# A change to a kernel

A Trainium2 kernel in raw Bass. Each change is traced through the code before it is run; then its result is given, and at the end why.

## The inputs

From the reference program:

~~~python
D_MODEL = 1024
BATCH = 1
SEQ = 1024
DEPTH = 1
CHUNK = 64
EPS = 1e-6
D_MIX = D_MODEL
CONV_K = 4
SSD_HEADS = 8
SSD_HEAD_DIM = 64
SSD_DIM = SSD_HEADS * SSD_HEAD_DIM
SSD_GROUPS = 2
SSD_STATE = 128
SSD_CONV_DIM = SSD_DIM + 2 * SSD_GROUPS * SSD_STATE
ATT_HEADS = 4
ATT_KV_HEADS = 2
ATT_HEAD_DIM = 64
ATT_DIM = ATT_HEADS * ATT_HEAD_DIM
ATT_KV_DIM = ATT_KV_HEADS * ATT_HEAD_DIM
WINDOW = 128
WIN_CHUNKS = WINDOW // CHUNK
GDN_HEADS = 4
GDN_HEAD_K = 64
GDN_HEAD_V = 64
GDN_KDIM = GDN_HEADS * GDN_HEAD_K
GDN_DIM = GDN_HEADS * GDN_HEAD_V
GDN_CONV_DIM = 2 * GDN_KDIM + GDN_DIM
FF = ((8 * D_MODEL // 3 + 255) // 256) * 256
IN_SIZES = (ATT_DIM, ATT_KV_DIM, ATT_KV_DIM,
            SSD_DIM, SSD_CONV_DIM, SSD_HEADS,
            GDN_CONV_DIM, GDN_DIM, GDN_HEADS, GDN_HEADS)
IN_COLS = sum(IN_SIZES)
GRID_W = 64
HEAD_DIM = 64
N_Q_HEADS = 8
N_KV_HEADS = 2
GQA_GROUP = N_Q_HEADS // N_KV_HEADS
ATTN_WIDTH = N_Q_HEADS * HEAD_DIM
Q_BLOCK = 128
CHUNK_2 = 128
def setup_inputs(seed=0):
    out = dict(first_inputs(seed))
    for name, value in second_inputs(seed + 1).items():
        if name != "x":
            out[name + "_2"] = value
    return out
def setup_inputs(seed=0):
    import zlib
    import numpy as np
    out = dict(_drawn_inputs(seed))
    spreads = {}
    factors = {'attn_sinks': 64.0,
     'ssd_conv_b': 5.304,
     'gdn_dt_bias': 33.688,
     'gdn_norm_w': 3.557,
     'norm_gain_2': 3.81,
     'q_gain_2': 8.0,
     'k_gain_2': 8.0,
     'ln_v_gain_2': 8.0,
     'ln_v_bias_2': 33.575,
     'b_spatial_2': 8.0,
     'b_merge_2': 8.0,
     'gdn_A_log': 8.0}
    for name, (base, spread) in spreads.items():
        noise = np.random.default_rng([zlib.crc32(name.encode()), seed]).standard_normal(out[name].shape)
        drawn = base * np.exp(spread * noise) if base else spread * noise
        out[name] = __import__('jax').numpy.asarray(drawn.astype(out[name].dtype))
    for name, factor in factors.items():
        out[name] = (out[name] * factor).astype(out[name].dtype)
    return out
~~~

## The kernel

This version passes the check below. Parts that the changes do not touch are left out, as marked.

~~~python
from contextlib import ExitStack
from itertools import islice
import numpy as np
import concourse.bass as bass
from concourse import mybir
F32 = mybir.dt.float32
F32R = mybir.dt.float32r
BF16 = mybir.dt.bfloat16
I32 = mybir.dt.int32
ALU = mybir.AluOpType
ACT = mybir.ActivationFunctionType
AX = mybir.AxisListType.X
P = 128
T = 1024
NT = T // P
# ... lines 16 to 25 left out
def consts_of_shapes():
    i = np.arange(P)
    ident = np.eye(P)
# ... lines 29 to 49 left out
def weight_units():
# ... lines 51 to 53 left out
        for s, kind in enumerate(kinds):
# ... lines 55 to 84 left out
    for _, _, _, _, parts, _ in DOWN:
        for p in PAIRS:
            ws.append(("ffn_w_down", None, p, parts))
# ... lines 88 to 93 left out
    for kind, j in [("v2", 0), ("ga", 0)] + [("vi", j) for j in range(4)] + [("ga", 1), ("u2", 0), ("u2", 1)]:
        second(kind, j)
    for kind, j in MERGED:
# ... lines 97 to 141 left out
def schedule(units):
    by = {u["kind"]: n for n, u in enumerate(units)}
# ... lines 144 to 147 left out
    def run(kinds, after=lambda kd: []):
        for kd in kinds:
            if kd not in begun:
                s.append(("unit", by[kd]))
            s.extend(sorted((x for d, x in late if d <= 0), key=lambda x: x[0] == "q2B"))
            late[:] = [(d - 1, x) for d, x in late if d > 0] + list(after(kd))
    def flush():
        s.extend([it for _, it in sorted(late, key=lambda x: x[0])])
        late.clear()
    s.append(("cols", 0))
# ... lines 158 to 178 left out
    def at(kind, c, lv=None):
# ... lines 180 to 206 left out
    begin([("q2", 4), ("q2", 0)],
          [],
          [("rows", (1, 1)), ("resid", (1, 1)), ("nsq", (2, 1)), ("norm", (2, 1)), ("load", 2)])
    run([("q2", j) for j in (4, 0, 1, 2, 3)], lambda kd: [(0, ("q2T", kd[1])), (1, ("q2B", kd[1]))])
# ... lines 211 to 229 stand in the diff
        run([("vi", j)], lambda kd: [(0, ("viT", kd[1]))])
    run([("ga", 1)])
    s.append(("ln", 0))
    run([("u2", 0), ("u2", 1)])
# ... lines 234 to 241 left out
    s.append(("sig", 0))
# ... lines 243 to 249 left out
    s.append(("splity", 7))
    s.append(("load", 4))
# ... lines 252 to 255 left out
def products_of(item):
    kind, a = item
    made = {"sa": ["bc0", "bc1"], "rk": ["kT", "qT"], "rj": ["kq0", "kq1"]}
    if kind in made:
# ... lines 260 to 266 left out
    return list(range({"cols": 1, "norm": 8, "mx": 8, "smT": 1, "acs": 1, "convT": 2, "zT": 2, "avT": 2, "q2T": 2, "q2B": 4, "v2T": 2, "viT": 2, "ln": 2, "a2x": 1, "a2v": 0 if kind != "a2v" or a[1] else 1, "a2o": 1,
                       "a2t": 1, "sp": 1, "c3": 1, "ly": 1, "uw": 1, "pa": 1, "sg": 1, "yo": 1, "yd": 1, "st": 1, "r1": 1, "r2": 1,
                       "ap": 2, "ao": 1}.get(kind, 0)))
def build_program(nc, a, out):
    ws, units = weight_units()
    unit_of = {u["kind"]: n for n, u in enumerate(units)}
    sched = schedule(units)
    made = [[x[1]] if x[0] == "unit" else [x[1][0]] if x[0] == "half" else [unit_of[x[1][0], x[1][1:3]]] if x[0] == "tk"
            else [x[1][0], x[1][0] + 1] for x in sched
# ... lines 276 to 285 stand in the diff
        if kind == "unit" or kind == "half" and j[1] == 0 or kind == "a2s":
            at_bank += at_bank % 2
            key, width = ("s", j) if kind == "a2s" else j if kind == "unit" else j[0], 2
        elif kind == "mul":
# ... lines 290 to 316 left out
        before = sorted({bank_last[b] for b in range(b0, b0 + width) if b in bank_last})
# ... lines 318 to 324 left out
    for x, it in enumerate(sched):
        kind, j = it
        if kind in ("unit", "half"):
# ... lines 328 to 338 left out
    for it in sched:
        kind, j = it
        if kind in ("unit", "half", "tk"):
# ... lines 342 to 344 left out
            if units[last_user[w]]["kind"] in EXTRA:
                job_of[w] = len(jobs)
                jobs.append(dict(key=w, slot=EXTRA[units[last_user[w]]["kind"]], user=last_user[w], freed=[]))
# ... lines 348 to 363 left out
        jobs.append(dict(key=key, slot=s0, user=user, freed=[jobs[x]["user"] for x in freed]))
# ... lines 365 to 368 left out
    for n, job in enumerate(jobs):
# ... lines 370 to 377 left out
    for it in sched:
        if it[0] == "tk" and it[1][2] < 3 and it == sched[place[unit_of[it[1][0], it[1][1:3]]]]:
            tok_count[unit_of[it[1][0], it[1][1:3]]] = len(tok_count) + 1
    quarter_jobs = [n for n, job in enumerate(jobs) if isinstance(job["key"], tuple)]
    hi_count_of = {n: x + 1 for x, n in enumerate(quarter_jobs)}
    def low_by(n):
        key = jobs[n]["key"]
        return "dve" if isinstance(key, tuple) and key[0] == "dm" and key[1] in (1, 2, 3, 5, 6) else "pool"
    def weight_op(n):
        key = jobs[n]["key"]
        return DOWN[key[1]][3] if key[0] == "dm" else (ADD, ADD, None, None, ADD, SUB, SUB)[MUL[key[1]]]
    def sum_maker(n):
        key = jobs[n]["key"]
# ... lines 391 to 394 left out
    for x, n in enumerate(y for y in quarter_jobs if weight_op(y) is not None):
        key, who = jobs[n]["key"], sum_maker(n)
# ... lines 397 to 401 left out
    for n in (ND * i + x for i in range(7) if DOWN[i][2] is not None for x in range(ND)):
        i, x = divmod(n, ND)
        sums_at.setdefault(ND * 4 + x if i == 5 else ND // 2 + 1 + x if i == 6 and x < 5 else n - 5, []).append(n)
# ... lines 405 to 409 left out
    for n, job in enumerate(jobs):
        at = max([at] + [place[k] for k in job["freed"]])
        if at < 0:
            first_jobs.append(n)
        else:
            jobs_at.setdefault(sched[at], []).append(n)
    stage_uses = {}
    for it in sched:
# ... lines 418 to 423 left out
    z_dram = nc.dram_tensor("z_spill", [T, 768], F32).ap()
    x1_dram = nc.dram_tensor("x1_spill", [T, D], F32).ap()
    x2_dram = nc.dram_tensor("x2_spill", [T, D], F32).ap()
    a_blocks = nc.dram_tensor("a_blocks", [NT, 4, 4, 32, 32], F32).ap()
    f_dram = nc.dram_tensor("f_spill", [16, P, 512], F32).ap()
    sig_dram = nc.dram_tensor("sig_spill", [STORED, P, 2 * T], F32).ap()
# ... lines 430 to 432 left out
    with ctx:
        def sem(name):
            return ctx.enter_context(nc.semaphore(name))
        def sbuf(name, shape, kb, dt=F32):
            return nc.alloc_sbuf_tensor_at(name, [P] + list(shape), dt, offset=SBUF_BASE + int(kb * 1024), align_bytes=8)
        hT = [sbuf("h_hi", [KD, T], 0, F32R), sbuf("h_lo", [KD, T], 32, F32R)]
# ... lines 439 to 444 left out
        ident = con[:, C_ID:C_ID + P]
# ... lines 446 to 455 left out
        sinkb = sbuf("sinkb", [4], 106.6875)
        ss = sbuf("ss", [NT], 106.75)
        rs = sbuf("rs", [NT], 106.8125)
        nv = sbuf("nv", [64], 106.875)
# ... lines 460 to 467 stand in the diff
        xin = sbuf("xin", [NT, D], 108)
        nsq = sbuf("nsq", [D], 176)
        BC = sbuf("BC", [4, T], 108)
        xs = sbuf("xs", [NT, 512], 124)
        Bt = sbuf("Bt", [NT, 256], 140)
        qkv = sbuf("qkv", [NT, 768], 148)
        aqT = sbuf("aqT", [2, T], 172)
        akT = sbuf("akT", [2, P + T], 180)
# ... lines 476 to 482 left out
        cin = sbuf("cin", [3 + T], 196)
        cacc = [sbuf(f"cacc{i}", [T], 200.5 + 4 * i) for i in range(2)]
# ... lines 485 to 531 left out
        f_at = {(p, m, t): sbuf(f"f{p}_{m}{t}", [512], f_home(p, m, t)[0]) for p in range(1, NF // 2) for m in range(2) for t in range(2)}
        f0 = sbuf("f0", [2, T], 156)
        f_at.update({(0, m, t): f0[:, m, 512 * t:512 * t + 512] for m in range(2) for t in range(2)})
        ring = [[sbuf(f"ring{i}_{k}", [512], (116, 120, 97, 101)[i] + 2 * k, F32R) for k in range(2)] for i in range(4)]
        sum_slots = [sbuf(f"fsum_early{n}", [512], 32 * (n % 2) + 4 * (n // 2)) for n in range(len(early_sums))]
        fsum = [sbuf(f"fsum{i}", [512], 212 + 2 * i) for i in range(2)]
        cmb = [[sbuf(f"cmb{q}_{i}", [4, 512], 108 + 16 * (1, 0, 2).index(q) + 8 * i, F32R) for i in range(2)] for q in range(3)]
        acc = sbuf("acc", [NT, D], 124)
        x1s = [sbuf("x1_first", [4, D], 188), sbuf("x1_second", [4, D], 172)]
        hfull = sbuf("hfull", [KD, T], 172)
        sg = [sbuf(f"sg{i}", [T], 204 + 4 * i) for i in range(2)]
        m1, m4, m3, ca = (sbuf(x, [512], 97 + 2 * i) for i, x in enumerate(("m1", "m4", "m3", "ca")))
# ... lines 544 to 551 left out
        aoT = sbuf("aoT", [4, T], 108)
        qp = sbuf("qp", [8, T], 124, F32R)
        kp = sbuf("kp", [2, 2, T], 156, F32R)
        vp = sbuf("vp", [NT, 2, P], 172, F32R)
        st2 = [sbuf(f"st2_{i}", [T], 180 + 4 * i) for i in range(2)]
        st2q = [sbuf(f"st2q_{i}", [T], 108 + 4 * i) for i in range(2)]
        tok = sbuf("tok", [NT, P], 188)
        sqs = sbuf("sqs", [NT, P], 180)
        rp1 = sbuf("rp1", [NT, P], 192)
        rope = sbuf("rope", [2, NT, P], 196)
        rp2 = sbuf("rp2", [NT, P], 204)
# ... lines 563 to 572 stand in the diff
        identr = sbuf("identr", [P], 105, F32R)
        vist = [sbuf(f"vist{i}", [T], 188 + 4 * i) for i in range(2)]
        wt = [sbuf("wt0", [512], 210), sbuf("wt1", [512], 220)]
        vv = sbuf("vv", [NT, 512], 172)
        vm = vv[:].rearrange("p c (i n) -> p c i n", i=4)
        uT = sbuf("uT", [4, T], 188)
        gaT0 = sbuf("gaT0", [T], 218.75)
        gaT1 = sbuf("gaT1", [T], 212)
# ... lines 581 to 585 left out
        quads = [sbuf(f"quad{i}", [2, T], (204, 172, 180, 212)[i]) for i in range(4)]
        quad_of = {kd: (n - 1) % 3 for n, kd in enumerate(MERGED) if n > 0}
        atT = [sbuf("at_hi", [4, T], 124, F32R), sbuf("at_lo", [4, T], 108, F32R)]
        gmT = [sbuf("gm_hi", [4, T], 140, F32R), sbuf("gm_lo", [4, T], 188, F32R)]
        yt = [sbuf(f"yt{i}", [T], 156 + 4 * i) for i in range(4)]
# ... lines 591 to 594 left out
        G = [ctx.enter_context(nc.psum_tensor(f"gemm{i}", [P, T], F32)) for i in range(2)]
# ... lines 596 to 606 left out
        N = {k: sem(k) for k in (
            "init_done", "masks_ready", "md_ready", "ss_ready", "diag_ready", "diag_scaled", "row_rs", "hi_ready", "conv_acc", "conv_act", "sm_abs", "sm_exp", "inv_done", "x_exp",
# ... lines 609 to 611 left out
            "ga_gated", "pt_used", "fold_ready", "tok_sq", "kx_ready", "ed_ready", "o_summed", "sq_ssd",
# ... lines 613 to 631 left out
        def unit_done(eng, n):
            kd = units[n]["kind"] if not isinstance(n, tuple) else (None,)
            if isinstance(n, tuple) and n[0] == "dm":
                _, i, x = n
# ... lines 636 to 645 left out
        def token_bank(name, h, c):
            return gemm_bank((name, h, c)) if c < 4 else S[prod[("tk", (name, h, 0, 1)), c - 4] % 4][:]
# ... lines 648 to 692 left out
        def scores_consumed(eng, h):
            gemm_consumed(eng, ("s", h))
# ... lines 695 to 733 left out
        def comb_low(eng, q, k):
            eng.wait_ge(N["comb_hi"], 4 * (1, 0, 2, 3, 4).index(q) + k + 1)
            _, _, _, x, dst = comb_of(q, k)
# ... lines 737 to 787 left out
        def side_product(eng, key):
            p = prod[key]
            eng.wait_ge(side_done[p % 4], p // 4 + 1)
            return S[p % 4]
        def side_consumed(eng, key):
            p = prod[key]
            eng.wait_ge(side_read[p % 4], p // 4 + 1)
        class Steps:
# ... lines 796 to 802 left out
            def frees(self, ins, key):
                p = prod[key]
                ins.then_inc(side_read[p % 4], 1)
                self.eng.wait_ge(side_read[p % 4], p // 4 + 1)
# ... lines 807 to 814 left out
            def frees_scores(self, ins, h):
                self.frees_gemm(ins, ("s", h))
        block = ctx.enter_context(nc.Block())
        def hslice(c):
            return slice(c * P, (c + 1) * P)
        def widen(ap, n):
            return ap.unsqueeze(2).to_broadcast([P, ap.shape[1], n])
        def h64(x):
            return x.rearrange("p (h d) -> p h d", d=64)
# ... lines 824 to 867 left out
        def _(sp):
# ... lines 869 to 924 left out
            for w in range(2, len(ws)):
# ... lines 926 to 948 left out
                if w in (down0 + 5, down0 + 12):
                    part = int(w == down0 + 12)
# ... lines 951 to 953 left out
                    for key, n in sorted(spilled.items(), key=lambda x: x[1]):
                        if n // 8 == part:
                            sp.dma_start(f_at[key][:], f_dram[n]).then_inc(f_in[part], 16)
# ... lines 957 to 959 left out
        def _(pool):
# ... lines 961 to 999 left out
            for it in sched:
# ... lines 1001 to 1006 left out
                if kind == "tk" and j[0] == "wo2" and j[2] == 3:
                    name, h, x, hf = j
                    part = slice(512 * h, 512 * h + 512)
# ... lines 1010 to 1084 left out
        def _(pe):
            mm, tr = nc.tensor.matmul, nc.tensor.transpose
# ... lines 1087 to 1091 left out
            def done(last, key):
                last.then_inc(side_done[prod[key] % 4], 1)
# ... lines 1094 to 1201 left out
            for it in sched:
# ... lines 1203 to 1329 left out
                elif kind in ("rk", "rj"):
                    c, z = j, j % 2
                    for key in products_of(it):
                        b = bank((it, key))
                        if key == "kT":
# ... lines 1335 to 1337 left out
                            for p in range(2):
                                tr(b[:, hslice(p)], qkv[:, c, 256 + p * P:256 + (p + 1) * P], ident)
                            for p in range(2):
                                last = tr(b[:, hslice(2 + p)], kb[z][:, hslice(p)], ident)
                        elif key == "qT":
                            for p in range(2):
                                last = tr(b[:, hslice(p)], qkv[:, c, hslice(p)], ident)
# ... lines 1345 to 1418 left out
                elif kind == "q2B":
                    pe.wait_ge(N["rope_done"], (j + 1) % 5 + 1)
                    for n in range(4):
                        b = bank((it, n))
                        for i in range(4):
                            last = tr(b[:, hslice(i)], rpd[:, 4 * (n % 2) + i, n // 2].rearrange("p a d -> p (a d)"), ident)
# ... lines 1425 to 1429 left out
                elif kind == "c3":
                    b = bank((it, 0))
                    (r1, t1), (r2, t2), _ = pair_of(3 + j // 4, j % 4)
# ... lines 1433 to 1436 left out
                elif kind == "a2s":
# ... lines 1438 to 1442 left out
                    banks_free(pe, ("s", j))
                    for s in range(2):
                        t = slice(s * 512, s * 512 + 512)
                        for part in range(2):
# ... lines 1447 to 1473 stand in the diff
                elif kind == "a2o":
                    side_consumed(pe, (("a2v", (j, 0)), 0))
# ... lines 1476 to 1486 stand in the diff
                    done(last, (it, 0))
                elif kind == "sp":
                    if j == 0:
                        pe.wait_ge(N["ln_done"], 1)
# ... lines 1491 to 1498 left out
        def _(act):
            step = Steps(act, act_step)
            af = nc.scalar.activation
            def tokens_copied(it, hf):
# ... lines 1503 to 1505 left out
                step.frees(af(tok_dest(it, hf), b[:].rearrange("p (c n) -> p c n", c=4), ACT.Copy), (it, hf))
# ... lines 1507 to 1510 left out
            def scaled_diag(stage, hf):
                act.wait_ge(N["row_rs"], 2 * stage + hf + 1)
                for c in range(4 * hf + 2, 4 * hf + 4):
                    step(af(diag[:, c, :], ident, ACT.Identity, scale=rs[:, c:c + 1]), "diag_scaled" if c % 2 else None)
            def squares(row, scratch, tiles, ready=lambda c: None):
                for c in tiles:
                    ready(c)
                    ins = af(scratch, row(c), ACT.Square, accum_out=ss[:, c:c + 1])
                    step(ins, "ss_ready" if c == tiles[-1] else None)
            def unit(n):
# ... lines 1521 to 1523 left out
                if kind == "conv":
# ... lines 1525 to 1530 left out
                    step(af(cin[:, 3:3 + T], g[:], ACT.Copy))
                    step.frees_gemm(af(buf[:], g[:], ACT.Identity, bias=cols[:, bcol:bcol + 1], scale=cols[:, wcol:wcol + 1]), n)
                    act.wait_ge(N["conv_acc"], j + 1)
                    step(af(BC[:, j - 4, :] if 4 <= j < 8 else buf[:], buf[:], ACT.Silu), "conv_act")
                elif kind == "sm":
# ... lines 1536 to 1538 left out
                    step.frees_gemm(af(buf[0:16, :], g[0:16, :], ACT.Copy), n)
                elif kind in ("z", "av", "q2", "v2", "vi"):
# ... lines 1541 to 1543 left out
                    f = {"z": ACT.Silu, "vi": ACT.Gelu_apprx_tanh}.get(kind, ACT.Copy)
                    step.frees_gemm(af(buf[:], g[:], f), n)
                elif kind == "aq":
                    gemm_product(act, n)
                    step.frees_gemm(af(aqT[:, j, :], g[:], ACT.Copy), n)
                elif kind == "ak":
                    gemm_product(act, n)
                    step(af(akT[0:64, 0, P:], g[0:64, :], ACT.Copy))
                    step.frees_gemm(af(akT[64:P, 1, P:], g[64:P, :], ACT.Copy), n)
# ... lines 1553 to 1559 left out
            def hi_of_quarter(n):
# ... lines 1561 to 1570 left out
                step(af(quarter(whi, slot), x, ACT.Copy), "w_quarter_hi")
            mul_before = [None]
            def block_hi(n):
# ... lines 1574 to 1581 left out
                x, y, _ = down_blocks(n)
# ... lines 1583 to 1593 left out
                step(af(ring[n % 4][0][:], x, ACT.Copy), "d_hi")
            def mul(j):
                n, i = j
                kind, before = units[n]["kind"][0], mul_before[0]
                def final(i):
                    m, t = mul_part((n, i))
                    count = 4 * pairs_before(n) + (2, 4, 5, 6).index(i) + 1
                    if units[n]["kind"] in MERGED:
# ... lines 1602 to 1604 left out
                        if kind in ("sga", "sgb"):
                            c = 88 + 8 * (kind == "sgb") + j + m
                            step(af(x, x, ACT.Sigmoid, bias=cols[:, c:c + 1]), "quad_ready")
# ... lines 1608 to 1620 left out
                if i in (0, 1, 3):
# ... lines 1622 to 1629 left out
                    if i == 0:
                        step.frees_gemm(af(dst, gemm_bank(j), ACT.Copy), j)
# ... lines 1632 to 1644 left out
            for it in sched:
# ... lines 1646 to 1656 left out
                elif kind == "comb":
# ... lines 1658 to 1661 left out
                    for k in range(4):
# ... lines 1663 to 1666 left out
                        _, _, _, x, dst = comb_of(j, k)
# ... lines 1668 to 1707 left out
                elif kind == "norm":
# ... lines 1709 to 1711 left out
                    for k in range(KD):
# ... lines 1713 to 1715 left out
                        step(af(hT[0][:, k, t], b[:], ACT.Identity, scale=cols[:, g0:g0 + 1]), "hi_ready")
                elif kind == "nk":
                    gemm_product(act, it)
                    step(af(hT[0][:, j, 0:512], gemm_bank(it), ACT.Identity, scale=cols[:, 80 + j:81 + j]), "hi_ready")
                elif kind == "mx":
                    for k in range(KD):
# ... lines 1722 to 1724 left out
                        step(af(dst, b[:], ACT.Copy) if gain is None else af(dst, b[:], ACT.Identity, scale=gain), "hi_ready")
                elif kind == "smT":
                    act.wait_ge(small_loaded, 16 * 7)
                    step(af(easm[:], alog[:], ACT.Exp))
                    act.wait_ge(N["sm_abs"], 1)
                    step(af(sm[2][:], sm[1][:], ACT.Exp, scale=-1.0), "sm_exp")
                elif kind == "acs":
                    act.wait_ge(N["sm_arg"], 1)
                    step(af(beta[:], sm[3][:, :, 8:12], ACT.Exp))
                    side_consumed(act, (it, 0))
                    step(af(eacs[:], nacs[:], ACT.Exp, scale=-1.0))
                    step(af(cd[:], cd[:], ACT.Exp), "eacs_ready")
# ... lines 1737 to 1749 left out
                elif kind == "as":
                    act.wait_ge(N["att_max"], j + 1)
                    g = gemm_bank(it)
                    for i in range(4):
                        ins = af(asb[:, i, :], g[:, 256 * i:256 * i + 256], ACT.Exp, bias=anm[:, i:i + 1], scale=0.125, accum_out=asum[:, i:i + 1])
# ... lines 1755 to 1758 left out
                    step(af(ads[:], ads[:], ACT.Exp), "att_exp")
                elif kind == "ap":
# ... lines 1761 to 1763 left out
                    step.frees(af(apT[:, 0:2], b[:].rearrange("p (i s n) -> p i s n", i=2, s=2), ACT.Copy), (it, 0))
                    b = side_product(act, (it, 1))
                    step.frees(af(apT[:, 2:4], b[:].rearrange("p (i s n) -> p i s n", i=2, s=2), ACT.Copy), (it, 1))
                elif kind == "pa":
# ... lines 1768 to 1771 left out
                    step.frees(af(Eg[z][:], four(b), ACT.Exp), (it, 0))
                    step(af(ed[:, c, 8:12], Eg[z][:, :, P - 1], ACT.Copy), "ed_ready")
                elif kind == "sa":
# ... lines 1775 to 1777 left out
                    for i in range(2):
                        b = side_product(act, (it, f"bc{i}"))
                        for h in range(4):
                            ins = af(E[z][:, 4 * i + h, :], b[:, hslice(h)], ACT.Exp, bias=nacs[:, c, 4 * i + h:4 * i + h + 1])
                            if h < 3:
                                step(ins)
                            else:
                                step.frees(ins, (it, f"bc{i}"))
                    step(af(ed[:, c, 0:8], E[z][:, :, P - 1], ACT.Copy), "ed_ready")
                elif kind == "st":
                    c, z = j, j % 2
                    act.wait_ge(N["gated"], c + 1)
                    for g in range(2):
                        t = slice(256 * g, 256 * g + 256)
                        step(af(mixs[z][:, t], xs[:, c, t], ACT.Square, accum_out=nss_s[:, c, g:g + 1]), "sq_ssd" if g else None)
                elif kind == "sn":
                    act.wait_ge(N["ssd_rs"], j + 1)
                    for c in range(4 * j, 4 * j + 4):
                        for g in range(2):
                            x = xs[:, c, 256 * g:256 * g + 256]
                            step(af(x, x, ACT.Identity, scale=nrs_s[:, c, g:g + 1]), "mix_ssd" if g else None)
                elif kind == "r2":
                    act.wait_ge(N["o_summed"], j + 1)
                    for h in range(4):
                        step(af(gsq[:], qkv[:, j, 64 * h:64 * h + 64], ACT.Square, accum_out=nss_g[:, j, h:h + 1]), "sq_gdn" if h == 3 else None)
                elif kind == "gx":
# ... lines 1804 to 1809 left out
                    for i, d in enumerate((X, XT)):
                        x = qkv[:, c, P * i:P * i + P].rearrange("p (h n) -> p h n", h=4)
                        for b in range(4):
                            n = slice(32 * b, 32 * b + 32)
                            m = con[:, C_B32 + 32 * b:C_B32 + 32 * b + 1]
                            step(af(d[z][:, :, n], x, ACT.Identity, scale=m), "x_exp" if i and b == 3 else None)
                elif kind == "rk":
# ... lines 1817 to 1822 left out
                    step(af(kv[0:64, :, 0, :], v[0:64, 0:2, :], ACT.Copy))
                    step(af(kv[64:P, :, 1, :], v[64:P, 0:2, :], ACT.Copy))
                    step.frees(af(kk[z][:], v[:, 2:4, :], ACT.Copy), (it, "kT"))
                elif kind == "uw":
                    b = side_product(act, (it, 0))
                    step.frees(af(uw[j % 2][:], b[:], ACT.Copy), (it, 0))
                elif kind == "load":
# ... lines 1830 to 1849 left out
                    elif j in (1, 2):
# ... lines 1851 to 1856 left out
                        act.wait_ge(x2_out[0], 16)
                        act.dma_start(rope[:].rearrange("p a c n -> p (a c n)"), a["con2"]).then_inc(rope_loaded, 16)
                        for i, name in enumerate(("q_gain_2", "k_gain_2")):
                            src = a[name]
# ... lines 1861 to 1867 stand in the diff
                            act.dma_start(bsp[64 * h:64 * h + 64], bass.AP(src.tensor, src.offset + h * P, [[0, 64], [2 * P, 4], [1, P]])).then_inc(ln_loaded, 16)
                        for i, name in enumerate(("ln_v_gain_2", "ln_v_bias_2")):
                            src = a[name]
                            act.dma_start(lnp[:, i, :], bass.AP(src.tensor, src.offset, [[0, P], [1, 512]])).then_inc(ln_loaded, 16)
# ... lines 1872 to 1878 left out
                elif kind == "q2B":
# ... lines 1880 to 1882 left out
                    for n in range(4):
# ... lines 1884 to 1886 left out
                        step(af(dst, b[:], ACT.Copy), "hi_ready")
                elif kind == "v2T":
                    for h in range(2):
                        b = side_product(act, (it, h))
                        dst = vp[:, 4 * h:4 * h + 4].rearrange("p c k (s d) -> p c k s d", s=2)[:, :, :, 0, :]
                        step(af(dst, b[:].rearrange("p (c k d) -> p c k d", c=4, k=2), ACT.Copy), "hi_ready")
                elif kind == "ln":
                    b = side_product(act, (it, 0))
                    step.frees(af(wsT[:, 0:4], b[:].rearrange("p (i n) -> p i n", i=4), ACT.Copy), (it, 0))
                    act.wait_ge(N["mean_done"], 1)
                    for c in range(NT):
# ... lines 1898 to 1922 stand in the diff
                        act.wait_ge(N["ga_gated"], 6)
                    else:
                        gemm_product(act, (last_merged, 1))
                        act.wait_ge(N["gb_used"], 8)
                    for k in range(4):
                        step(af((gmT if j else atT)[0][:, k, :], (uT if j else aoT)[:, k, :], ACT.Copy), "split_hi")
                elif kind == "splity":
# ... lines 1930 to 1932 left out
                    step(af(hT[0][:, j, :], yt[j % 4][:], ACT.Copy), "yT_hi")
                elif kind == "c2":
                    if j == 0:
                        side_consumed(act, (("a2t", NT - 1), 0))
                    act.wait_ge(N["c2_s"], j + 1)
                    step(af(cmb2[j // 4][0][:, j % 4, :], csum[j % 2][:], ACT.Copy), "c2_hi")
                elif kind == "c3":
                    (r1, t1), _, _ = pair_of(3 + j // 4, j % 4)
                    b = side_product(act, (it, 0))
                    step(af(hT[1][:, r1, t1], b[:], ACT.Copy), "hi_ready")
# ... lines 1943 to 1953 left out
                elif kind == "final":
                    act.wait_ge(N["rs_ready"], j + 1)
                    for c in range(4 * j, 4 * j + 4):
                        if c % 2 == 0:
                            act.wait_ge(N["ob_gained"], 8 + c + 1)
                            step(af(x2[:, c, :], x2[:, c, :], ACT.Identity, scale=rs[:, c:c + 1]))
# ... lines 1960 to 1965 left out
        def _(dve):
# ... lines 1967 to 1973 left out
            def rsqrt(dst, src, scale, name=None):
                x, t = nv[:, 0:src.shape[1]], nt_[:, 0:src.shape[1]]
                step(v.tensor_scalar(x, src, scale, EPS, ALU.mult, ALU.add))
# ... lines 1977 to 1983 left out
            def low(dst, b, hi, key=None, gain=None):
                hi_count[0] += 1
                dve.wait_ge(N["hi_ready"], hi_count[0])
                if gain is None:
                    ins = v.tensor_tensor(dst, b, hi, ALU.subtract)
                else:
                    ins = v.scalar_tensor_tensor(out=dst, in0=b, scalar=gain, in1=hi, op0=ALU.mult, op1=ALU.subtract)
                step.frees(ins, key)
# ... lines 1992 to 2004 left out
            def unit(n):
# ... lines 2006 to 2008 left out
                if kind == "conv":
                    m, buf = stage_of(kd)
                    gemm_consumed(dve, n)
                    for i in range(3):
                        wcol = i * 8 + j if j < 8 else 32 + i * 6 + j - 8
                        step(v.scalar_tensor_tensor(out=buf[:], in0=cin[:, i:i + T], scalar=cols[:, wcol:wcol + 1], in1=buf[:],
# ... lines 2015 to 2065 left out
            def mul(j):
# ... lines 2067 to 2069 left out
                def add(dst, x, op, last):
                    ins = v.tensor_tensor(dst, x, b, op)
# ... lines 2072 to 2138 left out
            def block_low(n):
# ... lines 2140 to 2142 left out
                x, y, _ = down_blocks(n)
# ... lines 2144 to 2146 left out
            def down_evict(i, c):
# ... lines 2148 to 2156 left out
                for t, h, op in adds:
                    x = acc[:, 4 * t + c, 512 * h:512 * h + 512]
                    ins = v.tensor_tensor(x, x, b, op)
# ... lines 2160 to 2175 left out
            for it in sched:
# ... lines 2177 to 2203 left out
                elif kind == "csum" and j in (0, 1, 3):
                    for k in range(4):
                        comb_source(dve, j, k)
                        x, y, op, dst, _ = comb_of(j, k)
                        step(v.tensor_tensor(dst, x, y, op), "comb_sum")
                elif kind == "csum":
                    for k in range(4):
                        comb_source(dve, j, k)
                        x, y, op, dst, _ = comb_of(j, k)
# ... lines 2213 to 2223 left out
                elif kind == "tk":
                    name, h, x, hf = j
                    part = slice(512 * h, 512 * h + 512)
                    for c in range(4 * hf, 4 * hf + 4) if x == 3 else ():
# ... lines 2228 to 2232 left out
                        else:
                            if (h, c) == (0, 0):
                                dve.wait_ge(x2_in, 32)
                            ins = v.tensor_tensor(ob[:, c, part], b, x2[:, c, part], ALU.add)
# ... lines 2237 to 2247 left out
                elif kind == "norm":
                    stage, hf = j
                    t = slice(hf * 512, hf * 512 + 512)
                    for k in range(KD):
                        b = side_product(dve, (it, k))
                        g0 = 64 + 8 * stage + k
                        if stage == 1:
                            hi_count[0] += 1
                            dve.wait_ge(N["hi_ready"], hi_count[0])
# ... lines 2257 to 2261 left out
                elif kind == "nk":
                    hi_count[0] += 1
                    dve.wait_ge(N["hi_ready"], hi_count[0])
# ... lines 2265 to 2366 left out
                elif kind == "ao":
                    b = side_product(dve, (it, 0))
                    for p in range(2):
                        o = atts[:, j, :].rearrange("p (k q d) -> p q k d", k=2, q=2)[:, p]
                        s = b[:, 0:256].rearrange("p (k q d) -> p q k d", k=2, q=2)[:, p]
                        ins = v.tensor_tensor(o, s, widen(aden[:, 2 * p:2 * p + 2], 64), ALU.mult)
                        if p == 0:
                            step(ins)
                        else:
                            step.frees(ins, (it, 0))
# ... lines 2377 to 2384 left out
                elif kind == "rk":
                    b = side_product(dve, (it, "qT"))
                    step.frees(v.tensor_copy(qT[:, j], b[:, 0:256].rearrange("p (a n) -> p a n", a=2)), (it, "qT"))
                elif kind == "rj":
                    c, z = j, j % 2
                    dve.wait_ge(N["ed_ready"], c + 1)
                    for p in range(2):
                        b = side_product(dve, (it, f"kq{p}"))
                        e = Eg[z][:, 2 * p:2 * p + 2, :].unsqueeze(2).to_broadcast([P, 2, 2, P])
                        step.frees(v.tensor_tensor(SQ[c][:, 2 * p:2 * p + 2], b[:].rearrange("p (h a n) -> p h a n", h=2, a=2), e, ALU.mult), (it, f"kq{p}"))
                elif kind == "sg":
# ... lines 2396 to 2399 left out
                    step.frees(v.tensor_tensor(E[z][:, 4:8, :], E[z][:, 4:8, :], over(b[:, P:2 * P], 4), ALU.mult), (it, 0))
# ... lines 2401 to 2425 left out
                elif kind == "ly":
                    c, lv = j
                    b = side_product(dve, (it, 0))
                    step.frees(v.tensor_tensor(Y[c % 3][:], four(b), over(con[:, C_LV + (lv - 5) * P:C_LV + (lv - 4) * P], 4), ALU.mult), (it, 0))
                elif kind == "lx":
# ... lines 2431 to 2433 left out
                    if lv == 5:
                        b = side_product(dve, (it, "x"))
                        step.frees(v.tensor_tensor(X[z][:], X[z][:], four(b), ALU.subtract), (it, "x"))
                    b = side_product(dve, (it, "t"))
                    step.frees(v.tensor_tensor(XT[z][:], XT[z][:], four(b), ALU.subtract), (it, "t"))
                elif kind == "r1":
# ... lines 2440 to 2443 left out
                    step.frees(v.tensor_tensor(h64(o1[:]), h64(b[:, 256:512]), widen(eacs[:, c, 8:12], 64), ALU.mult), (it, 0))
                elif kind == "r2":
# ... lines 2446 to 2448 left out
                    step.frees(v.tensor_tensor(tS[:], b[:, 256:512].rearrange("p (a n) -> p a n", a=2), over(blk, 2), ALU.mult), (it, 0))
# ... lines 2450 to 2452 left out
                elif kind == "yo":
# ... lines 2454 to 2459 left out
                    step.frees(v.tensor_tensor(h64(mixs[z][:]), h64(b[:]), widen(eacs[:, c, 0:8], 64), ALU.mult), (it, 0))
                    step(v.tensor_tensor(h64(Sst[:]), h64(Sst[:]), widen(cd[:, c, 0:8], 64), ALU.mult))
                elif kind == "yd":
                    b = side_product(dve, (it, 0))
                    m = mixs[j % 2][:]
                    step.frees(v.tensor_tensor(m, m, b[:], ALU.add), (it, 0))
                elif kind == "st":
                    b = side_product(dve, (it, 0))
                    step.frees(v.tensor_tensor(Sst[:], Sst[:], b[:], ALU.add), (it, 0))
# ... lines 2469 to 2485 left out
                elif kind == "v2T":
                    for h in range(2):
                        b = side_product(dve, (it, h))
                        d = vp[:, 4 * h:4 * h + 4].rearrange("p c k (s d) -> p c k s d", s=2)
                        low(d[:, :, :, 1, :], b[:].rearrange("p (c k d) -> p c k d", c=4, k=2), d[:, :, :, 0, :], (it, h))
                    for h in range(2):
                        r = slice(64 * h, 64 * h + 64)
                        for k in range(2):
                            step(v.tensor_copy(fold[r, 64 * k:64 * k + 64], ident[r, r]), "fold_ready" if h and k else None)
                elif kind == "ln":
                    b = side_product(dve, (it, 1))
                    step.frees(v.tensor_copy(wsT[:, 4:8], b[:].rearrange("p (i n) -> p i n", i=4)), (it, 1))
# ... lines 2498 to 2508 left out
                                                    op0=ALU.mult, op1=ALU.add), "ln_done" if c == NT - 1 else None)
                    gemm_consumed(dve, unit_of["ga", 1])
                    step(v.tensor_tensor(aoT[:, 1, :], aoT[:, 1, :], gaT1[:], ALU.mult), "ga_gated")
                elif kind == "a2s":
# ... lines 2513 to 2529 stand in the diff
                elif kind == "load" and j == 3:
                    gemm_consumed(dve, unit_of["ga", 0])
                    step(v.tensor_tensor(aoT[:, 0, :], aoT[:, 0, :], gaT0[:], ALU.mult), "ga_gated")
                    step(v.tensor_copy(identr[:], ident), "idr_ready")
# ... lines 2534 to 2542 left out
                elif kind == "c3":
                    (r1, t1), _, _ = pair_of(3 + j // 4, j % 4)
                    b = side_product(dve, (it, 0))
                    low(hT[0][:, r1, t1], b[:], hT[1][:, r1, t1], (it, 0))
                elif kind == "sp":
                    b = side_product(dve, (it, 0))
                    step.frees(v.tensor_tensor(vm[:, j], b[:].rearrange("p (i n) -> p i n", i=4), bsp[:], ALU.add), (it, 0))
# ... lines 2550 to 2564 left out
def kernel(**inputs):
# ... lines 2566 to 2577 left out
    out = nc.dram_tensor("out", (1, T, D), F32, kind="ExternalOutput").ap()
# ... lines 2579 to 2581 left out
~~~

## The check

Each version is built for the chip and then run in the instruction-level simulator with its race detector on. The run must end, and the outputs must be finite and agree with the reference within bounds. A version can fail by a data race, a semaphore race, a deadlock, NaN or inf, wrong values, a read of memory that it has not written, or a refusal by the build. The simulator fills memory that was never written with NaN and refuses most reads of bytes that still belong to an earlier tile.

## Change 1, to the kernel above

~~~diff
--- before.py
+++ after.py
@@ -211,19 +211,31 @@
     run([("v2", 0)], lambda kd: [(0, ("v2T", 0))])
     run([("ga", 0)])
     flush()
-    pairs = NT * 4
+    groups = 2 * NT
     def scores(n):
-        return [("a2s", n)] if n < 2 * pairs else []
+        return [("a2s", n)] if n < 4 * groups else []
     def exps(n):
-        return [("a2e", n)] if n < 2 * pairs else []
-    s += [("a2s", 0), ("a2s", 1), ("a2e", 0), ("a2s", 2), ("a2e", 1), ("a2s", 3), ("a2x", (0, 0)), ("a2e", 2),
-          ("a2x", (0, 1)), ("a2s", 4), ("a2e", 3)]
-    for m in range(pairs):
-        nxt = m + 1 < pairs
-        s += [("a2x", (m, 2))] + [("a2v", (m, 0)), ("a2x", (m, 3))] + exps(2 * m + 4) + [("a2v", (m, 1))] + scores(2 * m + 5)
-        s += [("a2x", (m + 1, 0))] * nxt + [("a2v", (m, 2))] + [("a2x", (m + 1, 1))] * nxt
-        s += [("a2v", (m, 3))] + exps(2 * m + 5) + scores(2 * m + 6)
-        s += [("a2t", m // 4 - 1)] * (m % 4 == 0 and m > 0) + [("a2o", m)]
+        return [("a2e", n)] if n < 4 * groups else []
+    def turned(n):
+        return [("a2x", (n // 8, n % 8))] if n < 8 * groups else []
+    s += scores(0) + scores(1)
+    for n in range(4):
+        s += exps(n) + scores(n + 2)
+    s += turned(0) + turned(1)
+    for g in range(groups):
+        ahead = 4 * g + 4
+        for k in range(8):
+            if k % 2 == 0 and k < 6:
+                s += exps(ahead + k // 2)
+            elif k == 5:
+                s += exps(ahead + 3)
+            x, v = turned(8 * g + k + 2), [("a2v", (g, k))]
+            s += v + x if k == 6 else x + v
+            if k % 2:
+                s += scores(ahead + (k + 3) // 2)
+            if k == 1 and g > 0:
+                s += [("a2t", (g - 1) // 2 - 1)] * (g % 2 and g > 1) + [("a2o", g - 1)]
+    s.append(("a2o", groups - 1))
     s += [("a2t", NT - 1), ("load", 3)]
     for j in range(4):
         s += [("c2", n) for n in range(3 * j, 3 * j + 3)]
@@ -276,10 +288,17 @@
             if x[0] == "unit" or x[0] in ("half", "tk") and x[1][-1] or x[0] == "mul" and x[1][1] == 0]
     assert sorted(sum(made, [])) == list(range(len(units)))
     prod, n = {}, 0
+    side_uses, turn = [0] * 4, 0
     for it in sched:
         for key in products_of(it):
-            prod[it, key] = n
-            n += 1
+            if it[0] == "a2v":
+                b = 3
+            elif it[0] in ("a2x", "a2o", "a2t"):
+                b, turn = turn % 3, turn + 1
+            else:
+                b, n = n % 4, n + 1
+            prod[it, key] = b + 4 * side_uses[b]
+            side_uses[b] += 1
     gemm_use, bank_last, bank_count, at_bank = {}, {}, [0] * 4, 0
     for it in sched:
         kind, j = it
@@ -460,8 +479,8 @@
         nt_ = sbuf("nt_", [64], 107.125)
         mean = sbuf("mean", [NT], 107.375)
         a2m = sbuf("a2m", [4], 107.4375)
-        a2d = sbuf("a2d", [8], 107.5)
-        a2r = sbuf("a2r", [2], 107.625)
+        a2d = sbuf("a2d", [12], 107.5)
+        a2r = sbuf("a2r", [4], 107.625)
         rs_res = sbuf("rs_res", [NT], 107.65625)
         rr = sbuf("rr", [64], 107.75)
         diag = sbuf("diag", [NT, P], 218.75)
@@ -563,10 +582,10 @@
         rpd = sbuf("rpd", [NT, 2, 2, 64], 208)
         fold = sbuf("fold", [P], 216)
         qkg = sbuf("qkg", [2, 64], 216.5)
-        Pb = [sbuf(f"Pb{i}", [T], 180 + 4 * i) for i in range(4)]
-        PT = [[sbuf(f"PT{i}_{k}", [512], 196 + 4 * i + 2 * k, F32R) for k in range(2)] for i in range(4)]
+        Pb = [sbuf(f"Pb{i}", [T], x) for i, x in enumerate((180, 184, 188, 192, 208, 97, 101))]
+        PT = [[sbuf(f"PT{i}_{k}", [512], 196 + 4 * i + 2 * k, F32R) for k in range(2)] for i in range(3)]
         ot = sbuf("ot", [512], 212)
-        ovt = [sbuf(f"ovt{i}", [256], 214 + i) for i in range(2)]
+        ovt = sbuf("ovt", [512], 214)
         cmb2 = [[sbuf(f"cmbs{q}_{i}", [4, 512], 124 + 16 * q + 8 * i, F32R) for i in range(2)] for q in range(3)]
         hF = [x[:].bitcast(F32) for x in hT]
         csum = [m1, ca]
@@ -1447,27 +1466,25 @@
                             last = mm(gemm_bank(("s", j))[:, t], qp[:, h, hslice(c)], kp[:, h // 4, part, t], start=part == 0, stop=part == 1)
                     last.then_inc(gemm_done[gemm_use["s", j][1]], 1)
                 elif kind == "a2x":
-                    m, q = j
+                    g, q = j
                     if q == 0:
-                        scores_consumed(pe, 2 * m)
-                        scores_consumed(pe, 2 * m + 1)
+                        for n in range(4):
+                            scores_consumed(pe, 4 * g + n)
                     b = bank((it, 0))
                     for i in range(4):
-                        last = tr(b[:, hslice(i)], Pb[(2 * m + i % 2) % 4][:, hslice(2 * q + i // 2)], ident)
+                        last = tr(b[:, hslice(i)], Pb[(4 * g + i) % 7][:, hslice(q)], ident)
                     done(last, (it, 0))
                 elif kind == "a2v":
-                    m, q = j
+                    g, q = j
                     if j == (0, 0):
                         for s in range(2):
                             side_consumed(pe, (("v2T", 0), s))
-                    key = ("a2v", (m, 0)), 0
+                    key = ("a2v", (g, 0)), 0
                     b = bank(key) if q == 0 else S[prod[key] % 4]
                     side_consumed(pe, (("a2x", j), 0))
-                    for i in range(2):
-                        for part in range(2):
-                            last = mm(b[:, 0:256], vp[:, 2 * q + i, m % 4 // 2, :], PT[q][part][:, 256 * i:256 * i + 256],
-                                      start=q == 0 and i == 0 and part == 0, stop=q == 3 and i == 1 and part == 1)
-                    if q < 3:
+                    for part in range(2):
+                        last = mm(b[:], vp[:, q, g % 2, :], PT[(8 * g + q) % 3][part][:], start=q == 0 and part == 0, stop=q == 7 and part == 1)
+                    if q < 7:
                         last.then_inc(N["pt_used"], 1)
                     else:
                         done(last, key)
@@ -1476,11 +1493,11 @@
                     if j == 0:
                         pe.wait_ge(N["fold_ready"], 1)
                     b = bank((it, 0))
-                    for i in range(2):
-                        last = mm(b[:, hslice(i)], ovt[j % 2][:, hslice(i)], fold[:], start=True, stop=True)
+                    for i in range(4):
+                        last = mm(b[:, 64 * i:64 * i + 64], ovt[:, hslice(i)], fold[:, 0:64], start=True, stop=True)
                     done(last, (it, 0))
                 elif kind == "a2t":
-                    side_consumed(pe, (("a2o", 4 * j + 3), 0))
+                    side_consumed(pe, (("a2o", 2 * j + 1), 0))
                     b = bank((it, 0))
                     for i in range(4):
                         last = tr(b[:, hslice(i)], ot[:, hslice(i)], ident)
@@ -1861,7 +1878,7 @@
                             act.dma_start(qkg[:, i, :], bass.AP(src.tensor, src.offset, [[0, P], [1, 64]])).then_inc(rope_loaded, 16)
                     elif j == 3:
                         side_consumed(act, (("a2t", NT - 1), 0))
-                        side_product(act, (("a2v", (NT * 4 - 1, 0)), 0))
+                        side_product(act, (("a2v", (2 * NT - 1, 0)), 0))
                         act.dma_start(wsr[:], a["w_spatial_2"].rearrange("g i j -> i g j")).then_inc(ln_loaded, 16)
                         src = a["b_spatial_2"]
                         for h in range(2):
@@ -1898,25 +1915,27 @@
                         step(af(lsq[:], vv[:, c, :], ACT.Square, bias=mean[:, c:c + 1], accum_out=ss[:, c:c + 1]), "ln_sq")
                 elif kind == "a2e":
                     act.wait_ge(N["a2_max"], j + 1)
-                    if j >= 4:
-                        side_product(act, (("a2x", (j // 2 - 2, 3)), 0))
+                    if j >= 7:
+                        side_product(act, (("a2x", ((j - 7) // 4, 7)), 0))
                     g = scores_product(act, j)
-                    step.frees_scores(af(Pb[j % 4][:], g[:], ACT.Exp, bias=a2m[:, j % 4:j % 4 + 1], scale=-1.0,
-                                         accum_out=a2d[:, j % 8:j % 8 + 1]), j)
+                    step.frees_scores(af(Pb[j % 7][:], g[:], ACT.Exp, bias=a2m[:, j % 4:j % 4 + 1], scale=-1.0,
+                                         accum_out=a2d[:, j % 12:j % 12 + 1]), j)
                 elif kind == "a2x":
-                    m, q = j
-                    if m > 0 and q < 3:
-                        act.wait_ge(N["pt_used"], 3 * (m - 1) + q + 1)
-                    elif m > 0:
-                        side_product(act, (("a2v", (m - 1, 0)), 0))
+                    n = 8 * j[0] + j[1]
+                    if n >= 3:
+                        g, q = (n - 3) // 8, (n - 3) % 8
+                        if q < 7:
+                            act.wait_ge(N["pt_used"], 7 * g + q + 1)
+                        else:
+                            side_product(act, (("a2v", (g, 0)), 0))
                     b = side_product(act, (it, 0))
-                    step(af(PT[q][0][:], b[:], ACT.Copy), "hi_ready")
-                elif kind == "a2v" and j[1] == 3:
+                    step(af(PT[n % 3][0][:], b[:], ACT.Copy), "hi_ready")
+                elif kind == "a2v" and j[1] == 7:
                     key = ("a2v", (j[0], 0)), 0
-                    if j[0] >= 2:
-                        side_product(act, (("a2o", j[0] - 2), 0))
+                    if j[0] >= 1:
+                        side_product(act, (("a2o", j[0] - 1), 0))
                     b = side_product(act, key)
-                    step.frees(af(ovt[j[0] % 2][:], b[:, 0:256], ACT.Copy), key)
+                    step.frees(af(ovt[:], b[:], ACT.Copy), key)
                 elif kind == "split4":
                     if j == 0:
                         gemm_product(act, (last_merged, 0))
@@ -2513,17 +2532,16 @@
                     g = scores_product(dve, j)
                     step(v.tensor_reduce(a2m[:, j % 4:j % 4 + 1], g[:], axis=AX, op=ALU.min), "a2_max")
                 elif kind == "a2x":
-                    q = j[1]
+                    q = (8 * j[0] + j[1]) % 3
                     b = side_product(dve, (it, 0))
                     low(PT[q][1][:], b[:], PT[q][0][:], (it, 0))
                 elif kind == "a2o":
-                    h = 2 * j % 8
-                    for i in range(2):
-                        scores_consumed(dve, 2 * j + i)
-                    step(v.reciprocal(a2r[:], a2d[:, h:h + 2]))
+                    h = 4 * j % 12
+                    for i in range(4):
+                        scores_consumed(dve, 4 * j + i)
+                    step(v.reciprocal(a2r[:], a2d[:, h:h + 4]))
                     b = side_product(dve, (it, 0))
-                    step.frees(v.tensor_tensor(h64(ot[:, h * 64:h * 64 + P]), b[:, 0:256].rearrange("p (h n) -> p h n", h=2)[:, :, 0:64],
-                                               widen(a2r[:], 64), ALU.mult), (it, 0))
+                    step.frees(v.tensor_tensor(h64(ot[:, 256 * (j % 2):256 * (j % 2) + 256]), h64(b[:, 0:256]), widen(a2r[:], 64), ALU.mult), (it, 0))
                 elif kind == "a2t":
                     b = side_product(dve, (it, 0))
                     step.frees(v.tensor_copy(aoT[:, :, hslice(j)], b[:].rearrange("p (i n) -> p i n", i=4)), (it, 0))
~~~

### Trace

1. Diff, in order.
   - Schedule: pairs of heads become 16 groups of four; order of `a2s`, `a2e`, `a2x`, `a2v`, `a2t`, `a2o`.
   - `prod`: `a2v` gets side bank 3, `a2x`/`a2o`/`a2t` rotate over banks 0 to 2.
   - `a2d` has 12 columns, `a2r` 4.
   - `Pb` has seven buffers, `PT` three pairs, `ovt` one of 512.
   - PE: transposes, value product, fold and `a2t` wait.
   - ACT: `load` 3 key, `Pb` and `PT` waits, `ovt` copy.
   - DVE: `PT` index, reciprocal, write of `ot`.

2. Coverage. `groups` is 16, so scores and exps run over 0..63 and transposes over 0..127. The prologue issues scores 0..5, exps 0..3, transposes 0 and 1. Group g adds exps 4g+4 (k=0), 4g+5 (k=2), 4g+6 (k=4), 4g+7 (k=5) and scores 4g+6, 4g+7, 4g+8, 4g+9. Group 0 gives exps 4..7 and scores 6..9; group 7 gives 32..35 and 34..37; group 15 gives none. `a2t` 0 comes in g=3, 6 in g=15, 7 at the end. Each item occurs once.

3. Numbers of `prod`. A value is `b + 4 * side_uses[b]`, so `%4` is the bank and `//4` its use count. The printed waits `side_done[p % 4], p // 4 + 1` and the matching read stay valid for uneven rotation. `products_of` gives `a2v` a product only at q=0. The body of `bank` is left out; with the same encoding a previous-use wait is still `p // 4`.

4. Bytes. `a2d` is 48 bytes from 107.5, ending 107.546875; `a2r` is 16 bytes from 107.625, ending 107.640625, below `rs_res` at 107.65625. `Pb` takes 180-196, 208-212, 97-101, 101-105; `PT` 196-208; `ot` 212-214; `ovt` 214-216; `fold` starts at 216 and `identr` at 105. The live attention tiles are disjoint: `vp` ends at 180.

5. Do older tenants survive under `Pb`? `rpd` (208-216) is read by PE in `q2B`. Exp 4 writes 208 only after `scores_product(act, 4)`, a PE completion later in PE order; the Trainium skill states that matmuls complete in program order. At 97-105 the older names include `ring` and `m1`, `m4`, `m3`, `ca`. The printed uses are the down and multiply stages before attention. Their last waits are left out.

6. Does `csum = [m1, ca]` overwrite `Pb` 5 or 6 early? The writer of `c2_s` is left out. If it is DVE, program order puts it after DVE's `a2t` copy, whose product follows every transpose on PE. ACT's own `c2` path waits for `a2t`. The writer on the page is not shown, so this remains a small risk rather than a finding.

7. `Pb` reuse. Exp n waits for `a2x ((n-7)//4, 7)`. Exp 7 replaces slot 0, last read by group 0, and waits for `a2x(0,7)`; exp 8 replaces head 1, also group 0; exp 11 replaces head 4 and waits for group 1. Right.

8. Can exp 4g+7 deadlock, since it stands before `a2x(g,7)` on ACT? PE reaches that transpose after `a2v(g,4)`, which needs only `a2x(g,4)` consumed. The bank's prior tenants are earlier transposes whose ACT copies precede the exp. The exp's max, `a2s` 4g+7, was issued at k=3. PE then finishes the transpose and the exp proceeds. At k=6, `a2x(g+1,0)` waits for exps up to 4g+7, which precede it. No cycle.

9. Scores. The two gemm bank pairs mean scores n need exp n-2: scores 4g+6 at k=1 follow exp 4g+4 at k=0, and scores 4g+9 at k=7 follow exp 4g+7 at k=5. `a2m` with four columns is then safe: max n comes after exp n-2, hence after exp n-4.

10. Is `a2d` overwritten before its reciprocal? `a2o` j reads columns 4j%12 onward: 0, 4, 8, 0. Exp 4j+12 reuses the first. It waits for max 4j+12, which DVE issues in group j+1 at k=5, after `a2o` j at k=1. The reciprocal is a completed `step` by then. `scores_consumed` on the four exps covers the read after write.

11. `PT` reuse. Transpose n=3 waits `pt_used` 1 (product 0); n=10 waits for the done of `a2v` group 0 (product 7); n=11 has g=1, q=0 and waits 8, the first increment of group 1; n=127 has g=15, q=4 and waits 110 = 7*15+5. Transpose 8g+k+2 stands before product 8g+k and needs 8g+k-1, already issued. DVE writes the low half only after `hi_ready`, so inherits the wait; its index `(8g+q)%3` equals ACT's.

12. Rotation with extra turns. In an odd group from g=3 on the order is x(8g+3), `a2t`, `a2o`, x(8g+4). Their tenants three turns back are x(8g), x(8g+1) or later ones, and at latest x(8g+3) for x(8g+4); each has its ACT and DVE readers earlier in the queues. `a2t` waits for `a2o` 2j+1, issued one group before. No cycle.

13. Arithmetic. Each transpose bank holds four heads times 128 queries for key tile q. `vp[:, q, g % 2, :]` is the matching KV head, since heads 4(g%2)..+3 share it and the scores select `h // 4`. Output is 128 x 512 fp32, one bank, and the group starts at q=0 part 0 alone. In bank 3 only `a2v` writes, so no other start clears its bits.

14. Fold. `ovt[:, hslice(i)]` as stationary and `fold[:, 0:64]` yield queries by 64, hi rows plus lo rows, as `fold` holds the identity in both halves. The four starts in one bank clear bits, not data, by the Trainium skill's PSUM page, and nothing accumulates. `a2r` of four widened to 64 matches 256 columns; `ot` gets halves j%2.

15. `ovt` and `ot`. ACT's copy for group g waits for the done of `a2o` g-1, which is in group g at k=1, before k=7. PE reads after `side_consumed` of `a2v`. DVE's `a2o` 2 follows `a2t` 0 on PE, whose transposes then are complete. `load` 3 waits for group 15, the valid new key.

16. No printed line yields a fault. The riskiest new access is `Pb` at 97-105; its start is closed by `scores_product(act, j)` towards PE users, and its end by the `a2t` product towards DVE. The forecast is that this version passes, with the unseen users of 97-105 and the body of `bank` as the remaining doubt.

Verdict before the run: it passes the check (chance of passing: 82 in 100).

### Result

The version passed the check. It also gave the right result on a Trainium2 chip.

## Why change 1 passed

A near version deadlocked:

~~~text
DeadlockException: Deadlock detected!
simulate(): machine quiescent with 15 timeline(s) still parked — deadlock:
  Core 0: DVE waits for PE, PE waits for DVE.
  Core 0: DVE is stuck at I-24229 (TensorCopy, kernel.py:2547): side_done0 (Sem125) is 131 and must be >= 134. PE I-12003 (Matmult, kernel.py:1503) would add 1, but comes 3 instructions after I-12000, where PE is stuck; 10 more instructions would add to it.
  Core 0: PE is stuck at I-12000 (Matmult, kernel.py:1503): side_read0 (Sem129) is 131 and must be >= 133. DVE I-24229 (TensorCopy, kernel.py:2547) would add 1, but DVE is stuck at it; 10 more instructions would add to it.
[cut]
~~~

From that version to this one:

~~~diff
--- before.py
+++ after.py
@@ -236,5 +236,5 @@
             if k == 1 and g > 0:
                 s += [("a2t", (g - 1) // 2 - 1)] * (g % 2 and g > 1) + [("a2o", g - 1)]
-    s += [("a2t", NT - 2), ("a2o", groups - 1)]
+    s.append(("a2o", groups - 1))
     s += [("a2t", NT - 1), ("load", 3)]
     for j in range(4):
~~~

The easiest place to break is the hand-written order of keyed items. Each side product is numbered through `prod[it, key] = b + 4 * side_uses[b]`, so an item that occurs twice keeps only its last number. Here each occurs once: the loop issues `a2t` 0 to 6, the last of these in g=15, and the tail adds only `("a2t", NT - 1)`, which is 7.

The near version's tail also had `("a2t", NT - 2)`, a second `a2t` 6. Its first occurrence then took the number of the second. Five turns lie between the two: `a2o` 14 and the transposes (15, 4) to (15, 7). Both occurrences fall in bank 0: the first is use 131, the transpose (15, 5) is use 132, and the second is use 133.

The message fits. At the first occurrence PE needs `side_read0` at 133 and finds 131; DVE needs `side_done0` at 134 and also finds 131. The missing increments come from the stuck item itself and from products behind it. The message's lines 1503 and 2547 are the `a2t` transposes on PE and their copy on DVE, and only the repeated `a2t` 6 has a number two uses too high, so the blamed pair is its first occurrence.

The rule comes from the code: waits take their number from a dictionary, so an item must be scheduled once. In this version `s.append(("a2o", groups - 1))` keeps that.

The trace in hindsight. The decisive step is 2, "Each item occurs once", with step 3 on the uneven bank counts.
Step 11, "stands before product 8g+k", is false at k=6, where `v + x` puts the product first.
Step 12, "issued one group before", fails for `a2t` 7, which follows `a2o` 15 in the tail.
Step 13, "In bank 3 only `a2v` writes", holds only during attention; other kinds use `n % 4`.
Step 5 puts the printed uses of 97-105 before attention, but `csum` is used after it, as step 6 says.
Step 3 assumed the left-out body of `bank`; the message's 133 beside 134 agrees with `p // 4`. Steps 5 and 6 left open the users of 97-105; the check and the chip run showed no fault there.

To carry over. When a schedule whose items key a dictionary of product numbers is reordered by hand, count that every item, the tail's included, is issued exactly once, because a repeated item can make its first occurrence wait for counts that only later products supply.
